# A change to a kernel

A Trainium2 kernel in Tile. Each change is traced through the code before it is run; then its result is given, and at the end why.

## The inputs

From the reference program:

~~~python
D_MODEL = 1024
BATCH = 1
SEQ = 512
DEPTH = 1
POOL_WINDOWS = (2, 4, 8, 16)
N_POOL_GROUPS = len(POOL_WINDOWS)
POOL_WIDTH = D_MODEL
POOL_GROUP = POOL_WIDTH // N_POOL_GROUPS
HEAD_DIM = 64
N_Q_HEADS = D_MODEL // HEAD_DIM
N_KV_HEADS = 2
GQA_GROUP = N_Q_HEADS // N_KV_HEADS
WINDOW = 128
BLOCK = 128
ROPE_DIM = HEAD_DIM // 4
ROPE_THETA = 500000.0
Q_WIDTH = N_Q_HEADS * HEAD_DIM
KV_WIDTH = N_KV_HEADS * HEAD_DIM
D_FF = 2816
CONV_WIDTH = 3
EPS = 1e-6
IN_WIDTH = POOL_WIDTH + Q_WIDTH + 2 * KV_WIDTH + 2 * D_MODEL
N_META = 16
GRID_W = 64
DN_HEADS = 4
DN_HEAD_DIM = 128
DN_WIDTH = DN_HEADS * DN_HEAD_DIM
DN_CHUNK = 64
CONV_W = 5
AT_Q_HEADS = 8
AT_KV_HEADS = 2
AT_HEAD_DIM = 64
AT_WIDTH = AT_Q_HEADS * AT_HEAD_DIM
AT_KV_WIDTH = AT_KV_HEADS * AT_HEAD_DIM
Q_BLOCK = 128
ROPE_THETA_2 = 10000.0
ROPE_AXIS_DIM = AT_HEAD_DIM // 2
D_FF_2 = 4 * D_MODEL
MIX_WIDTH = DN_WIDTH + AT_WIDTH
IN_COLS = 4 * DN_WIDTH + 4 * DN_HEADS + AT_WIDTH + 2 * AT_KV_WIDTH
def setup_inputs(seed=0):
    out = dict(first_inputs(seed))
    for name, value in second_inputs(seed + 1).items():
        if name != "x":
            out[name + "_2"] = value
    return out
def setup_inputs(seed=0):
    import zlib
    import numpy as np
    out = dict(_drawn_inputs(seed))
    spreads = {}
    factors = {'q_norm': 8.0,
     'k_norm': 8.0,
     'sinks': 53.69,
     'conv_b': 3.098,
     'dn_out_norm_2': 11.736,
     'q_norm_2': 24.29,
     'k_norm_2': 24.654,
     'norm_mix_pre_2': 2.869,
     'norm_mix_post_2': 4.116,
     'norm_mlp_pre_2': 15.132,
     'norm_mlp_post_2': 57.929}
    for name, (base, spread) in spreads.items():
        noise = np.random.default_rng([zlib.crc32(name.encode()), seed]).standard_normal(out[name].shape)
        drawn = base * np.exp(spread * noise) if base else spread * noise
        out[name] = __import__('jax').numpy.asarray(drawn.astype(out[name].dtype))
    for name, factor in factors.items():
        out[name] = (out[name] * factor).astype(out[name].dtype)
    return out
~~~

## The kernel

This version passes the check below. Parts that the changes do not touch are left out, as marked.

~~~python
from contextlib import ExitStack
import numpy as np
import concourse.bass as bass
import concourse.tile as tile
from concourse import mybir
F32 = mybir.dt.float32
F32R = mybir.dt.float32r
BF16 = mybir.dt.bfloat16
I32 = mybir.dt.int32
AF = mybir.ActivationFunctionType
ALU = mybir.AluOpType
AX = mybir.AxisListType
PSUM = bass.MemoryType.PSUM
P = 128
D = 1024
NT = 512
NM = 16
# ... lines 18 to 22 left out
def build(tc, I, O, dbg=None):
    nc = tc.nc
    V, S, G, T = nc.vector, nc.scalar, nc.gpsimd, nc.tensor
    es = ExitStack()
    cst = es.enter_context(tc.tile_pool(name="cst", bufs=1))
# ... lines 28 to 30 left out
    sm = es.enter_context(tc.tile_pool(name="sm", bufs=2))
# ... lines 32 to 43 left out
    def bank(name, tag="mm"):
        tag = banks["n"].get("is", {}).get(tag, tag)
        if tag not in banks["n"]:
            turn[tag] = turn.get(tag, 0) + 1
            tag = tag[turn[tag] % len(tag)]
        return banks["pool"].tile([P, 512], F32, name=name, tag=tag, bufs=banks["n"][tag])
# ... lines 50 to 62 left out
    def split(src, hi, lo, eng=None):
        S.copy(hi, src)
        (eng or V).tensor_tensor(lo, src, hi.bitcast(F32), ALU.subtract)
# ... lines 66 to 71 left out
        for _ in range(3):
# ... lines 73 to 89 left out
    at1 = at1_es.enter_context(tc.tile_pool(name="at1", bufs=1))
    ident = cst.tile([P, P], F32, name="ident")
# ... lines 92 to 108 left out
    def bcast(ap, shape):
        return ap.to_broadcast(list(shape))
    def norm_rows(acc, dim, name, meta=False, bc=None, tiles=range(4)):
# ... lines 112 to 131 left out
        if meta:
            dm = sm.tile([NM, NM], F32, name=f"dm_{name}", tag="dm", bufs=1)
            V.tensor_scalar(dm, ident[:NM, :NM], r[:NM, nt:n], None, ALU.mult)
            pm = bank(f"nm_{name}", "pv")
# ... lines 136 to 146 left out
        S.activation(hh, src, AF.Copy, scale=g)
        V.scalar_tensor_tensor(hl, src, g, hh.bitcast(F32), ALU.mult, ALU.subtract)
    def norm_cols(xs, gname, name):
        hs, ls = [], []
        acc = at(f"acc{name}", "acc")
        for k in range(KD):
            hh, hl = at(f"{name}h{k}", "Ah", F32R), at(f"{name}l{k}", "Al", F32R)
# ... lines 154 to 178 left out
    for k in range(KD):
        xt = at(f"x{k}", "X")
        nc.sync.dma_start(xt, I["xT"][:, k])
        hh, hl = at(f"h1h{k}", "Ah", F32R), at(f"h1l{k}", "Al", F32R)
# ... lines 183 to 211 left out
        for kq in range(4):
# ... lines 213 to 223 left out
        for kq in range(2):
# ... lines 225 to 288 left out
        S.activation(out, z, AF.Tanh, bias=hb[:, t:t + 1], scale=0.5)
# ... lines 290 to 310 left out
    def a1_s(n):
# ... lines 312 to 320 left out
        for hp in range(4):
            ps = bank(f"s{i}_{kv}_{hp}", "s")
            for j in range(2):
                h = hp * 2 + j
# ... lines 325 to 328 left out
            for j in range(2):
                h = hp * 2 + j
# ... lines 331 to 333 left out
        for h in range(8):
            S.activation(sb[:, h, :nk], sb[:, h, :nk], AF.Exp, bias=ng[:, h:h + 1], accum_out=dn[:, h:h + 1])
        V.tensor_tensor(es_, sink[:, hs], mx, ALU.subtract)
        S.activation(es_, es_, AF.Exp)
# ... lines 338 to 343 left out
    def a1_v(n):
# ... lines 345 to 350 left out
        for kt in kts:
            tok = i - 1 + kt
            c = (kt - k0) * P
            for par in range(2):
                ps = bank(f"pt{i}_{kv}_{kt}_{par}", "tu")
                for j in range(4):
                    T.transpose(ps[:, j * P:j * P + P], sb[:, 2 * j + par, c:c + P], ident)
                ph = at1.tile([P, 512], F32R, name=f"ph{i}_{kv}_{kt}_{par}", tag="ph", bufs=2)
                pl = at1.tile([P, 512], F32R, name=f"pl{i}_{kv}_{kt}_{par}", tag="pl", bufs=2)
                split(ps, ph, pl)
# ... lines 361 to 372 left out
    for g in range(4):
        pdh, pdl = [], []
        for t in (2 * g, 2 * g + 1):
            ps = proj_cols(I["w_u"][t], f"u{t}", h1h, h1l)
            u = at1.tile([P, 16 + NT], F32, name=f"pu{t}", tag="pu", bufs=3)
            G.memset(u[:, :16], 0.0)
# ... lines 379 to 381 left out
            while w < (2 << g):
                s2 = at1.tile([P, 16 + NT], F32, name=f"ps{t}_{w}", tag="pu", bufs=3)
                G.tensor_tensor(s2[:, w:], s[:, w:], s[:, :16 + NT - w], ALU.add)
                if 2 * w < (2 << g):
                    G.memset(s2[:, :w], 0.0)
# ... lines 387 to 390 left out
            V.scalar_tensor_tensor(pd, s[:, 16:], 1.0 / w, u[:, 16:], ALU.mult, ALU.subtract)
            V.tensor_tensor(pd[:, :n], s[:, 16:16 + n], invcnt[:, g, :n], ALU.mult)
            V.tensor_tensor(pd[:, :n], pd[:, :n], u[:, 16:16 + n], ALU.subtract)
            hh = at1.tile([P, NT], F32R, name=f"pdh{t}", tag="pdh", bufs=2)
            hl = at1.tile([P, NT], F32R, name=f"pdl{t}", tag="pdl", bufs=2)
            split(pd, hh, hl)
            pdh.append(hh)
            pdl.append(hl)
# ... lines 399 to 404 left out
        for d in range(2):
            t = 2 * g + d
            ps = bank(f"pm{t}")
# ... lines 408 to 410 left out
            a = at(f"ap{t}", "X")
            S.activation(a, ps, AF.Copy, scale=hps[:, t:t + 1])
# ... lines 413 to 416 left out
    for t in range(8):
        V.tensor_tensor(ap_[t], ap_[t], gat[t // 4][:, t % 4], ALU.add)
        hh, hl = at(f"mh{t}", "Ah", F32R), at(f"ml{t}", "Al", F32R)
        split(ap_[t], hh, hl)
        mh.append(hh)
        ml.append(hl)
    at1_es.close()
    x1 = []
    for t in range(8):
        ps = proj_cols(I["w_out"][t], f"wo{t}", mh, ml)
        xt = at(f"xr{t}", "X")
# ... lines 428 to 432 left out
    f1 = f1_es.enter_context(tc.tile_pool(name="f1", bufs=1))
# ... lines 434 to 437 left out
    def up_conv(t):
        nup[0] += 1
        ps = proj_cols(I["w_up"][t], f"up{t}", h2h, h2l, tag=("mm", "s", "mm", "t", "mm", "s", "u")[nup[0] % 7])
# ... lines 441 to 444 left out
        S.activation(y, u[:, 2:], AF.Identity, bias=vcol("conv_b", t), scale=vcol("conv_w", 88 + t))
# ... lines 446 to 448 left out
    for hf in range(2):
        sh, sl = [], []
        for j in range(11):
# ... lines 452 to 455 left out
            S.activation(th, yg, AF.Tanh, scale=0.5)
# ... lines 457 to 459 left out
            hl = f1.tile([P, NT], F32R, name=f"fl{t}", tag="fl", bufs=11)
            split(th, hh, hl, G)
            sh.append(hh)
            sl.append(hl)
# ... lines 464 to 466 left out
    f1_es.close()
    x2 = x1
    dump("x2", x2)
    if dbg == "b1":
        bank_es[0].close()
        es.close()
# ... lines 473 to 477 left out
    set_banks("ps2", **{t: 1 for t in "abcuxyzv"}, **{"is": {"mm": "abc", "s": "xyz", "pv": "v"}})
    p_es = ExitStack()
    dp = p_es.enter_context(tc.tile_pool(name="dp", bufs=1))
    a_es = ExitStack()
    a2 = a_es.enter_context(tc.tile_pool(name="a2", bufs=1))
# ... lines 483 to 491 left out
    G.memset(zero, 0.0)
# ... lines 493 to 497 left out
    V.tensor_reduce(accm[:, 0:NM], msq, AX.X, ALU.add)
    uh, ul = [], []
    for k in range(KD):
        g = vcol("norm_mix_pre", k)
        hh, hl = at(f"uh{k}", "Ah", F32R, NM + NT), at(f"ul{k}", "Al", F32R, NM + NT)
        scaled_split(mt[:, k], g, hh[:, :NM], hl[:, :NM])
        scaled_split(x2[k], g, hh[:, NM:], hl[:, NM:])
        uh.append(hh)
        ul.append(hl)
# ... lines 507 to 510 left out
    def proj_rows2(kvp):
# ... lines 512 to 514 left out
        pss = [bank(f"pa{kvp}_{i}", "sssu"[i] if kvp else ("mm", "mm", "mm", "u")[i]) for i in range(4)]
        if kvp:
            pss.append(bank("pa_m", "pv"))
        for kq in range(KD // kper):
            wh, wl = wload(I["w_aqkv"][4 * kvp + kq], WU, f"aqkv{kvp}_{kq}")
            for kk in range(kper):
                k = kq * kper + kk
                c = slice(kk * ncol, kk * ncol + ncol)
                for i, (t0, n) in enumerate(tl):
                    t = slice(t0, t0 + n)
                    mm3(pss[i][:n, :ncol], uh[k][:, t], ul[k][:, t], wh[:, c], wl[:, c], k == 0, k == KD - 1)
        for i, (t0, n) in enumerate(tl):
            S.activation(akv[:n, i] if kvp else aq[i][:n, :ncol], pss[i][:n, :ncol], AF.Copy, scale=ru[:n, i:i + 1])
# ... lines 528 to 530 left out
    for a in (0, 128, 256):
        G.memset(v2[:, :, a:a + 64], 0.0)
    def norm_rope2(E, pool, i0, ni, z, n, nh, w, scale, name):
        m = ni * nh
        qd = pool.tile([P, m, 2, 64], F32, name=f"qe{name}", tag=f"qe{m}", bufs=1)[:n]
        q0 = qd[:, :, 0]
        q4 = q0.rearrange("p (i h) d -> p i h d", i=ni)
        S.activation(q4, z, AF.Square)
        ss = sm.tile([P, 8], F32, name=f"ss2{name}", tag="ss")[:n, :m]
        V.tensor_reduce(ss, q0, AX.X, ALU.add)
        V.tensor_scalar(ss, ss, 1.0 / 64, EPS, ALU.mult, ALU.add)
        r = rsqrt(ss, m, f"2{name}", parts=n)
        if scale != 1.0:
            V.tensor_scalar(r, r, scale, None, ALU.mult)
        E.tensor_tensor(z, z, bcast(r.rearrange("p (i h) -> p i h", i=ni)[:, :, :, None], [n, ni, nh, 64]), ALU.mult)
        E.tensor_tensor(z, z, bcast(w[:n, None, None, :], [n, ni, nh, 64]), ALU.mult)
        if i0 is None:
            V.tensor_copy(q4, z)
        else:
            z6 = z.rearrange("p i h (a b f) -> p i h a b f", a=2, b=2)
            q6 = q4.rearrange("p i h (a b f) -> p i h a b f", a=2, b=2)
            for a in range(2):
                t1 = pool.tile([P, 2, ni, nh, 16], F32, name=f"rt2{name}", tag=f"rt2{m}", bufs=2)
                xa, xb = z6[:, :, :, a, 0], z6[:, :, :, a, 1]
                cs = bcast(tab[:, i0:i0 + ni, None, a * 16:a * 16 + 16], [P, ni, nh, 16])
                sn = bcast(tab[:, i0:i0 + ni, None, 32 + a * 16:48 + a * 16], [P, ni, nh, 16])
# ... lines 557 to 560 left out
                E.tensor_tensor(q6[:, :, :, a, 0], q6[:, :, :, a, 0], t1[:, 0], ALU.subtract)
                E.tensor_tensor(q6[:, :, :, a, 1], q6[:, :, :, a, 1], t1[:, 1], ALU.add)
        S.copy(qd[:, :, 1], q0)
        return qd.rearrange("p h a d -> p h (a d)")
    def kv_prep2():
        for i in range(5):
            n = toks[i][1]
            S.copy(vmid(v2, i, n), akv[:n, i, 128:256].rearrange("p (v d) -> p v d", d=64))
        kd = norm_rope2(V, a2, 0, 4, akv[:, :4, :128].rearrange("p i (h d) -> p i h d", d=64), P, 2, wqk2[:, 1], 1.0, "k")
        km = norm_rope2(V, a2, None, 1, akv[:NM, 4:, :128].rearrange("p i (h d) -> p i h d", d=64), NM, 2, wqk2[:, 1], 1.0, "m")
        for kv in range(2):
            ps = bank(f"k2t{kv}", "s")
            for i in range(4):
                T.transpose(ps[:, i * P:i * P + P], kd[:, i * 2 + kv], ident)
            split(ps, kh2[kv][:, :NT], kl2[kv][:, :NT])
        ps = bank("k2tm", "s")
        for kv in range(2):
            T.transpose(ps[:, kv * NM:kv * NM + NM], km[:, kv], ident[:NM, :NM])
        for kv in range(2):
            split(ps[:, kv * NM:kv * NM + NM], kh2[kv][:, NT:], kl2[kv][:, NT:])
    def proj528(w, name, M=P, tags=("mm", "mm")):
        wh, wl = wload(w, 8 * M, name)
        out = []
        for a in range(2):
            ps = bank(f"pd{a}_{name}", tags[a])[:M, :264]
            t = slice(a * 264, a * 264 + 264)
            for k in range(KD):
                c = slice(k * M, k * M + M)
# ... lines 589 to 596 left out
    rq = dp.tile([P, 4, 4], F32, name="rq")
    dns = [(h, w) for h in range(4) for w in "kqv"]
    DT = [("mm", "mm"), ("mm", "s"), ("mm", "mm"), ("s", "mm")]
    def dn_conv(n):
# ... lines 601 to 605 left out
        u = a2.tile([P, 532], F32, name=f"cu_{name}", tag="cu", bufs=2)
# ... lines 607 to 617 left out
        S.activation(y, u[:, c0 + 2:c0 + 2 + nn], AF.Copy, scale=vcol("conv_w_2", 24 + t))
        for j in (0, 1, 3, 4):
            V.scalar_tensor_tensor(y, u[:, c0 + j:c0 + j + nn], vcol("conv_w_2", 12 * j + t), y, ALU.mult, ALU.add)
        S.activation(u[:, c0:c0 + nn], y, AF.Tanh, scale=0.5)
        V.scalar_tensor_tensor(y, u[:, c0:c0 + nn], 1.0, y, ALU.add, ALU.mult)
        cv[n] = y
    def dn_rows(n):
# ... lines 625 to 628 left out
        if w == "v":
            ps = bank(f"tr_v{h}", "s")
            for c in range(4):
                T.transpose(ps[:, c * P:c * P + P], y[:, NM + c * P:NM + c * P + P], ident)
            pm = bank(f"trm_v{h}", "pv")
            T.transpose(pm[:NM, :P], y[:, :NM], ident)
            vt[h] = dp.tile([P, 4, P], F32, name=f"vt{h}", tag="vt", bufs=4)
            for c in range(4):
                S.activation(vt[h][:, c], ps[:, c * P:c * P + P], AF.Copy, scale=sk[h][:, c:c + 1])
            S.activation(vtm[:, h], pm[:NM, :P], AF.Copy, scale=sk[h][:NM, 4:5])
# ... lines 639 to 642 left out
        for a, x in ((0, k[:, NM:]), (5, y)):
            ps = bank(f"tr_{a}{h}", "su"[a // 5])
            sq = at(f"lq{a}{h}", "sq")
            for c in range(4):
                s = slice(c * P, c * P + P)
                T.transpose(ps[:, s], x[:, s], ident)
            for c in range(4):
                s = slice(c * P, c * P + P)
                S.activation(sq[:, s], ps[:, s], AF.Square, scale=0.5, accum_out=t[:, a + c:a + c + 1])
            if a == 0 and h < 2:
                kt[h] = kts0[:, h]
                S.copy(kt[h], ps)
        pm = bank(f"trm_k{h}", "pv")
        T.transpose(pm[:NM, :P], k[:, :NM], ident)
        S.copy(ktm[:, h], pm[:NM, :P])
        S.activation(sq[:NM, :P], ktm[:, h], AF.Square, scale=0.5, accum_out=t[:NM, 4:5])
# ... lines 659 to 662 left out
        V.tensor_scalar(rq[:, :, h], r[:, 5:9], 0.5 * P ** -0.5, None, ALU.mult)
        V.scalar_tensor_tensor(t[:, :5], r[:, :5], 0.25, r[:, :5], ALU.mult, ALU.mult)
        b = beta.rearrange("p c (d h) -> p c d h", d=2)[:, :, :, h]
        V.tensor_tensor(b, b, bcast(t[:, :5, None], [P, 5, 2]), ALU.mult)
    proj_rows2(1)
    kv_prep2()
    pa, pb = proj528(I["w_ab"], "ab", M=16)
# ... lines 670 to 672 left out
    ab = a2.tile([P, 5, 16], F32, name="ab")
    V.memset(ab[:, 4], 0.0)
    ps = bank("abt", "pv")
    for c in range(4):
        T.transpose(ps[:, c * 16:c * 16 + 16], abT[:, NM + c * P:NM + c * P + P], ident[:16, :16])
    T.transpose(ps[:NM, 64:80], abT[:, :NM], ident[:16, :16])
    V.tensor_copy(ab[:, :4], ps[:, :64].rearrange("p (c e) -> p c e", c=4))
    V.tensor_copy(ab[:NM, 4], ps[:NM, 64:80])
    beta = dp.tile([P, 5, 8], F32, name="beta")
    S.activation(beta, ab[:, :, 0:8], AF.Tanh, scale=0.5)
    V.tensor_scalar(beta, beta, 0.5, 0.5, ALU.mult, ALU.add)
    gx, ge, gs, pl = (a2.tile([P, 5, 8], F32, name=f"g{n}") for n in "xesp")
    ga = a2.tile([P, 8], F32, name="ga")
    V.tensor_tensor(gx, ab[:, :, 8:16], bcast(dt_b[:, None, :], [P, 5, 8]), ALU.add)
    V.tensor_scalar(ge, gx, 0.0, 2.0, ALU.min, ALU.mult)
    V.tensor_tensor(ge, ge, gx, ALU.subtract)
    S.activation(ge, ge, AF.Exp)
# ... lines 690 to 698 left out
    V.tensor_scalar(gx, gx, 0.0, None, ALU.max)
    V.scalar_tensor_tensor(gx, pl, 2.0, gx, ALU.mult, ALU.add)
    S.activation(ga, a_log, AF.Exp)
    V.tensor_scalar(ga, ga, -1.0, None, ALU.mult)
    V.tensor_tensor(gx, gx, bcast(ga[:, None, :], [P, 5, 8]), ALU.mult)
    gr = a2.tile([P, 2, 4, 4], F32, name="gr")
    V.tensor_copy(gr, gx.rearrange("p c (d h) -> p d c h", d=2)[:, :, :4])
    grh, grl = (dp.tile([P, 2, 4, 4], F32R, name=f"gr{n}") for n in "hl")
    split(gr, grh, grl)
# ... lines 708 to 710 left out
    T.matmul(ps[:NM, 32:40], mask[0][:NM, :NM], gx[:NM, 4], start=True, stop=True)
# ... lines 712 to 714 left out
    egc = dp.tile([P, 2, 4, 4], F32, name="egc")
    egn = dp.tile([P, 2, 4, 4], F32, name="egn")
    gn = dp.tile([P, 2, 4, 4], F32, name="gn")
    V.tensor_scalar(gn, gc, -1.0, None, ALU.mult)
    S.activation(egc, gn, AF.Exp, scale=-1.0)
    V.tensor_scalar(egn, egc, -1.0, None, ALU.mult)
# ... lines 721 to 723 left out
    def a2_q(n):
        i, kv = items2[n]
        z = aq[i][:, kv * 256:kv * 256 + 256].rearrange("p (i h d) -> p i h d", i=1, d=64)
        qd = norm_rope2(G, dp, i, 1, z, P, 4, wqk2[:, 0], 0.125, f"q{i}_{kv}")
        ps = bank(f"q2t{i}_{kv}", "s")
        for j in range(4):
            T.transpose(ps[:, j * P:j * P + P], qd[:, j], ident)
        q = qst2[:, n % 2]
        S.copy(q, ps)
        V.tensor_tensor(q[64:128], ps[64:128], q[64:128].bitcast(F32), ALU.subtract)
        q2[n] = q
    sb2, pv2 = {}, {}
    def a2_scores(m):
# ... lines 737 to 742 left out
        for j in range(2):
            for hf in range(2):
                def piece(j=j, hf=hf):
                    ps = bank(f"s2{m}_{j}_{hf}", "s")[:, :264]
                    c = slice(hf * 264, hf * 264 + 264)
# ... lines 748 to 750 left out
                    V.tensor_tensor_reduce(sb[:, j, c], ps, bcast(zero, [P, 264]), 1.0, st[:, 0, j:j + 1] if hf else NEG,
                                           ALU.add, ALU.max, st[:, hf, j:j + 1])
                    if hf:
                        V.tensor_scalar(st[:, 2, j:j + 1], st[:, 1, j:j + 1], -1.0, None, ALU.mult)
                        S.activation(sb[:, j], sb[:, j], AF.Exp, bias=st[:, 2, j:j + 1], accum_out=st[:, 3, j:j + 1])
# ... lines 756 to 761 left out
    def a2_values(m):
# ... lines 763 to 769 left out
        for kt_ in range(5):
            def piece(kt_=kt_):
                nk = toks[kt_][1]
                ps = bank(f"p2t{m}_{kt_}", "s")[:, :256]
                for j in range(2):
                    T.transpose(ps[:nk, j * P:j * P + P], sb[:, j, kt_ * P:kt_ * P + nk], ident)
                p_ = dp.tile([P, 256], F32, name=f"p2{m}_{kt_}", tag="p2", bufs=4)[:nk]
                S.copy(p_, ps[:nk])
                T.matmul(pv, v2[:nk, kt_, a:a + 128], p_, start=par == 0 and kt_ == 0, stop=par == 1 and kt_ == 4)
            yield piece
    def a2_out(m):
        n, par = divmod(m, 2)
        if par:
            i, kv = items2[n]
            S.copy(aq[i][:, kv * 256:kv * 256 + 256], pv2[n])
    def a2_step(st):
        ps, pv = (list(a2_scores(st)) if st < 16 else []), (list(a2_values(st - 1)) if st else [])
# ... lines 787 to 798 left out
    V.tensor_copy(identb, ident)
    maskr = dp.tile([P, 2, P], F32R, name="maskr")
    S.copy(maskr.rearrange("p d i -> p (d i)"), mk2)
    V.tensor_scalar(maskb.rearrange("p d i -> p (d i)"), mk2, 1.0, -NEG, ALU.subtract, ALU.mult)
    aq = [at(f"aq{i}", "X") for i in range(4)]
    proj_rows2(0)
    def silu_z(h):
        ps = proj_cols(I["w_dn"][12 + h], f"z{h}", [u[:, NM:] for u in uh], [u[:, NM:] for u in ul])
        z = a2.tile([P, NT], F32, name=f"sz{h}", tag="sz", bufs=1)
        V.tensor_tensor(z, ps, rubc[:, NM:], ALU.mult)
        th = at(f"zt{h}", "sq")
        S.activation(th, z, AF.Tanh, scale=0.5)
        V.scalar_tensor_tensor(z, th, 1.0, z, ALU.add, ALU.mult)
        nc.sync.dma_start(szd[h], z)
    def dn_z(n):
        if n in ZAT:
            silu_z(ZAT.index(n))
    skewed(12, dn_conv, dn_rows, dn_z)
    prio3 = tc.cur_priority
    tc.cur_priority = prio3 + A2P
    a2_q(0)
    for st in range(17):
        if st % 2 == 0 and st < 14:
            a2_q(st // 2 + 1)
        a2_step(st)
    tc.cur_priority = prio3
# ... lines 825 to 836 stand in the diff
    gl = dp.tile([P, 2, 4, 4], F32, name="gl")
    ew = d2.tile([P, 2, 4, 4], F32, name="ew")
    egl = d2.tile([P, 2, 4, 4], F32, name="egl")
    bew = d2.tile([P, 2, 4, 4], F32, name="bew")
# ... lines 841 to 852 stand in the diff
            T.matmul(pq[:, s], kT[h][:, sk], qT[h][:, s], start=True, stop=True)
# ... lines 854 to 860 stand in the diff
                T.matmul(pg[:, c * P:c * P + P], bcast(g[:, d, c, h:h + 1], [P, P]), maskr[:, d], start=False, stop=n == 1 and c == 3)
        last = P - 1 if d == 0 else 0
        V.tensor_copy(gl[:, d, :, h], c4(pg)[:, :, last])
        em = at(f"mT{nm}", "Al")
        for c in range(4):
            s = slice(c * P, c * P + P)
            S.activation(em[:, s], pg[:, s], AF.Exp, bias=gn[:, d, c, h:h + 1])
        mT[h, d] = em
    def g_dir(h, d):
        pk, pq = gram[h]
        nm = f"{h}_{d}"
        m_ = mT[h, d]
        qk_ = at(f"qkd{nm}", "Ah")
        V.tensor_tensor(qk_, pq, m_, ALU.mult)
        qkd[h, d] = qk_
# ... lines 876 to 886 stand in the diff
        V.tensor_tensor(dgm, bcast(ident[:NM, None, :NM], [NM, 8, NM]), bcast(gcm[:, :, None], [NM, 8, NM]), ALU.mult)
        T.matmul(pm[:NM, 128:256], ones[:NM, :NM], dgm.rearrange("p a i -> p (a i)"), start=True, stop=True)
        gb = pm[:NM, 128:256].rearrange("p (a i) -> p a i", a=8)
        V.tensor_tensor(ewm, gb[:, :, NM - 1], gcm, ALU.subtract)
        dm = dgm
        S.activation(ewm, ewm, AF.Exp)
        V.tensor_tensor(ewm, ewm, beta[:NM, 4], ALU.mult)
        V.tensor_tensor(dm, gb, bcast(gcm[:, :, None], [NM, 8, NM]), ALU.subtract)
        V.tensor_scalar(dm, dm, 0.0, None, ALU.min)
# ... lines 896 to 963 stand in the diff
            pt = bank(f"kr{h}", "ua"[hp])
            for c in range(4):
                T.transpose(pt[:, c * P:c * P + P], kT[h][:, NM + c * P:NM + c * P + P], ident)
# ... lines 967 to 979 stand in the diff
        um = d2.tile([NM, P], F32, name=f"um{h}_{d}", tag="um", bufs=2)
        V.tensor_scalar(um, pt[:NM, 128:256], ewm[:, a:a + 1], None, ALU.mult)
        T.matmul(pt[:, 256:384], ktm[:, h], um, start=True, stop=True)
        SS[h, d] = ssl[d][:, h]
        S.copy(SS[h, d], pt[:, 256:384])
    def inv_start(h):
# ... lines 986 to 992 stand in the diff
        if l == 0:
            Y[h, d] = at(f"Y{h}_{d}", "X" if h < 2 else "Al")
        if l < 2:
            V.transpose(Y[h, d], x_)
            return
        pt = bank(f"yt{h}_{d}", tag4(h, d))
        for c in range(4):
            s = slice(c * P, c * P + P)
            T.transpose(pt[:, s], x_[:, s], ident)
        S.copy(Y[h, d], pt)
    bts = {}
    def inv_b(h, d, l):
        nm = f"{h}_{d}_{l}"
        al = d2.tile([P, NT], F32, name=f"al{nm}", tag="cx", bufs=4)
        G.tensor_tensor(c4(al), c4(mT[h, d]), bcast(mlev[d][l][:, None, :], [P, 4, P]), ALU.mult)
        pb = bank(f"lb{nm}", tag4(h, d))
        for c in range(4):
            s = slice(c * P, c * P + P)
            T.matmul(pb[:, s], al[:, s], X[h, d][:, s], start=True, stop=True)
        bt = at(f"bt{nm}", "sq")
        S.copy(bt, pb)
        bts[h, d] = bt
    def inv_x(h, d, l):
        x_, y_, bt = X[h, d], Y[h, d], bts[h, d]
        px = bank(f"lx{h}_{d}_{l}", tag4(h, d))
        for c in range(4):
            s = slice(c * P, c * P + P)
            if l < 2:
                T.matmul(px[:, s], y_[:, s], bt[:, s], start=True, stop=True)
            else:
# ... lines 1023 to 1028 stand in the diff
    def slot(k):
        turns2[k] += 1
        return csl[k][:, turns2[k] % csl[k].shape[1]]
    def chain(h, d, st, pc):
        c = st if d == 0 else 3 - st
        s = slice(c * P, c * P + P)
        s_ = SS[h, d]
        q = [pc[:, j * P:j * P + P] for j in range(4)]
        mm = [T.matmul(q[0], kT[h][:, NM + c * P:NM + c * P + P], s_, start=True, stop=True)]
        r_ = slot("r")
        V.scalar_tensor_tensor(r_, q[0], egn[:, d, c, h:h + 1], vt[h][:, c], ALU.mult, ALU.add)
        mm.append(T.matmul(q[1], Y[h, d][:, s], r_, start=True, stop=True))
        vn = slot("vn")
        if st < 3:
            w_ = slot("w")
            V.tensor_scalar(w_, q[1], bew[:, d, c, h:h + 1], None, ALU.mult)
        S.activation(vn, q[1], AF.Copy, scale=beta[:, c, d * 4 + h:d * 4 + h + 1])
        if st < 3:
            mm.append(T.matmul(q[2], kt[h][:, s], w_, start=True, stop=True))
        mm.append(T.matmul(q[3], qT[h][:, s], s_, start=True, stop=True))
        mm.append(T.matmul(q[0], qkd[h, d][:, s], vn, start=True, stop=True))
        if st < 3:
            V.scalar_tensor_tensor(s_, s_, egl[:, d, c, h:h + 1], q[2], ALU.mult, ALU.add)
        o = O_[h][:, s]
        t = o if st < 2 else slot("o")
        S.activation(t, q[3], AF.Copy, scale=egq[:, d, c, h:h + 1])
        if st > 1:
            G.tensor_tensor(o, o, t, ALU.add)
        t = slot("o")
        S.activation(t, q[0], AF.Copy, scale=rq[:, c, h:h + 1])
        G.tensor_tensor(o, o, t, ALU.add)
        return mm
    mixh, mixl, zt = [None] * 8, [None] * 8, {}
    def finish(hp, cs):
        nm = f"{hp}_{cs.start}"
        hc = [(hh, c) for hh in range(2) for c in range(2)]
        o_ = [c4(O_[2 * hp + hh])[:, cs][:, c] for hh, c in hc]
        sq = at(f"oq{nm}", "sq").rearrange("p (a i) -> p a i", a=4)
        t = sm.tile([P, 4], F32, name=f"os{nm}", tag="os")
        for a in range(4):
            S.activation(sq[:, a], o_[a], AF.Square, scale=P ** -0.5, accum_out=t[:, a:a + 1])
        V.tensor_scalar(t, t, EPS, None, ALU.add)
        r = rsqrt(t, 4, f"o{nm}", fam="o")
        V.tensor_scalar(r, r, 0.5, None, ALU.mult)
        pt = bank(f"ot{nm}", "v").rearrange("p (h c i) -> p h c i", h=2, c=2)
        for a, (hh, c) in enumerate(hc):
            S.activation(o_[a], o_[a], AF.Copy, scale=r[:, a:a + 1])
            T.transpose(pt[:, hh, c], o_[a], ident)
        for hh in range(2):
            h = 2 * hp + hh
            z = zt[h, cs == OUTER]
            V.scalar_tensor_tensor(z, pt[:, hh], vcol("dn_out_norm", 0), z, ALU.mult, ALU.mult)
            split(z, c4(mixh[h])[:, cs], c4(mixl[h])[:, cs], G)
        if dbg is not None and "dn" in O:
            for hh in range(2):
                h = 2 * hp + hh
                nc.sync.dma_start(c4(O["dn"][h * P:h * P + P])[:, cs], zt[h, cs == OUTER])
    OUTER, INNER = slice(0, 4, 3), slice(1, 3)
    def attention_part():
        for t in range(4, 8):
            mixh[t] = d4.tile([P, NT], F32R, name=f"xh{t}")
            mixl[t] = at(f"xl{t}", "Al", F32R)
# ... lines 1091 to 1118 stand in the diff
    for h in range(2, 4):
        O_[h] = d2.tile([P, NT], F32, name=f"O{h}", tag="cx", bufs=4)
    for a in range(4):
        for j, cs in enumerate((INNER, OUTER)):
            zt[a, j] = z2[:, a, j] if a < 2 else dp.tile([P, 256], F32, name=f"zz{a}_{j}", tag="p2", bufs=4)
            zt[a, j] = zt[a, j].rearrange("p (c i) -> p c i", c=2)
            nc.sync.dma_start(zt[a, j], c4(szd[a])[:, cs])
        mixh[a] = dp.tile([P, NM + NT], F32R, name=f"xh{a}", tag="k2", bufs=4)[:, :NT]
    for a in range(2):
        xl = dp.tile([P, 2, NM + NT], F32R, name=f"xl{a}", tag="sb2", bufs=2)
        mixl[2 * a], mixl[2 * a + 1] = xl[:, 0, :NT], xl[:, 1, :NT]
    for st in range(4):
        for h in range(2):
            for d in range(2):
                chain(h, d, st, bank(f"ca{h}_{d}_{st}", "cu"[d]))
    finish(0, INNER)
    finish(0, OUTER)
    order2 = (1, 2, 0, 3)
    atags = {1: "xy", 2: "za", 0: "bc", 3: "uv"}
    cols2 = [slice(0, NT), slice(NT, D)]
    pss, nmm = {}, {}
    def wout2(k, name="", free=None):
# ... lines 1141 to 1145 left out
        for j, c in enumerate(cols2):
            split(raw[:, c], free[0][j], free[1][j], G)
# ... lines 1148 to 1152 left out
    def mix_mm(w, k, i, hv):
# ... lines 1154 to 1156 left out
        t = slice(i * P, i * P + P)
# ... lines 1158 to 1165 left out
    h3 = [at(f"h3{t}", "X") for t in range(8)]
# ... lines 1167 to 1169 left out
    for st in range(4):
        for h in range(2, 4):
            for d in range(2):
                mms += chain(h, d, st, bank(f"ca{h}_{d}_{st}", "abcu"[h % 2 * 2 + d]))
# ... lines 1174 to 1181 left out
    for n, m in enumerate(fill):
# ... lines 1183 to 1188 left out
    def mix_norm(i):
        for hv in range(2):
            S.activation(at(f"mq{i}_{hv}", "bc"), pss[i, hv], AF.Square, scale=D ** -0.5, accum_out=ssm[:, i, hv:hv + 1])
        t = dp.tile([P, 1], F32, name=f"ms{i}", tag="ms", bufs=2)
        V.scalar_tensor_tensor(t, ssm[:, i, 0:1], EPS, ssm[:, i, 1:2], ALU.add, ALU.add)
        r = rsqrt(t, 1, f"m{i}", fam="m", pool=dp)
        for hv in range(2):
            m = at(f"mr{i}_{hv}", "sq")
            S.activation(m, pss[i, hv], AF.Copy, scale=r)
            pt = bank(f"mt{i}_{hv}", atags[i][hv])
            for j in range(4):
                T.transpose(pt[:, j * P:j * P + P], m[:, j * P:j * P + P], ident)
            for j in range(4):
                x = h3[hv * 4 + j][:, i * P:i * P + P]
                V.scalar_tensor_tensor(x, pt[:, j * P:j * P + P], vcol("norm_mix_post", hv * 4 + j), x, ALU.mult, ALU.add)
# ... lines 1204 to 1209 left out
    w1h = d2.tile([P, 2, NT], F32R, name="w1h", tag="x", bufs=2)
    w2l = dp.tile([P, 2, NT], F32R, name="w2l", tag="kts", bufs=1)
    w2h = [d2.tile([P, NT], F32R, name=f"w2h{j}", tag="cx", bufs=4) for j in range(2)]
# ... lines 1213 to 1223 left out
    d_es.close()
    p_es.close()
    f_es = ExitStack()
    f2 = f_es.enter_context(tc.tile_pool(name="f2", bufs=1))
# ... lines 1228 to 1231 left out
    def relu2(t, ps):
# ... lines 1233 to 1237 left out
        split(s_, sh[t], sl[t])
    wts = [wload(I["w_up2"][t], WU, f"up2{t}") for t in range(3)]
    pss = [bank(f"up2{t}", "xyz"[t]) for t in range(3)]
    for cs in (INNER, OUTER):
        for (wh, wl), ps in zip(wts, pss):
            for k in range(KD):
                w = slice(k * P, k * P + P)
# ... lines 1245 to 1247 left out
    set_banks("ps3", mm=8)
# ... lines 1249 to 1251 left out
    def h3_rows(i, hv):
        ps = bank(f"h3r{i}_{hv}")
        for t in range(4):
            T.transpose(ps[:, t * P:t * P + P], h3[hv * 4 + t][:, i * P:i * P + P], ident)
        c = slice(hv * NT, hv * NT + NT)
        S.copy(h3r[:, i, c], ps)
# ... lines 1258 to 1260 left out
    def finish_rows(i, hv, ps):
        c = cols2[hv]
        V.tensor_tensor(fo[:, i, c], ps, fo[:, i, c], ALU.add)
        S.activation(at(f"foq{i}_{hv}", "sq"), fo[:, i, c], AF.Square, scale=D ** -0.5, accum_out=ssf[:, i, hv:hv + 1])
        (V if i == 3 and hv else G).tensor_tensor(fo[:, i, c], fo[:, i, c], gpost[:, c], ALU.mult)
# ... lines 1266 to 1273 left out
    for p_, (k0, nk, kl) in enumerate(PASSES):
# ... lines 1275 to 1287 left out
        pss = [[bank(f"wd2{p_}_{i}_{hv}", "mm") for hv in range(2)] for i in range(4)]
        def part(w, j, i, hv):
            t, c = slice(i * P, i * P + P), cols2[hv]
# ... lines 1291 to 1298 left out
        for i in range(4):
            for hv in range(2):
# ... lines 1301 to 1303 left out
                if p_ == 0:
                    S.copy(f_, pss[i][hv])
# ... lines 1306 to 1309 left out
    f_es.close()
    bank_es[0].close()
    es.close()
# ... lines 1313 to 1319 left out
    for _ in range(4):
# ... lines 1321 to 1341 left out
def cols(v):
    return v.reshape(-1, P).T
def wtiles(w):
    k, n = w.shape
    return np.ascontiguousarray(w.reshape(k // P, P, n // P, P).transpose(2, 1, 0, 3).reshape(n // P, P, k))
def layout(inp):
    f = np.float32
    A = {}
    A["ident"] = np.eye(P, dtype=f)
    A["xT"] = np.ascontiguousarray(inp["x"][0].T.reshape(8, P, NT).transpose(1, 0, 2))
    A["pos"] = np.ascontiguousarray(inp["positions"].reshape(4, P).T)
    vec = np.zeros((P, NVEC), f)
    for n in ("attn_norm", "b_gate", "pool_scale", "ffn_norm", "conv_b", "conv_w"):
        c = cols(inp[n][0].reshape(-1))
        vec[:, VEC[n]:VEC[n] + c.shape[1]] = c
    ic = np.zeros((4, 16), f)
    for g in range(4):
        ic[g] = f(1) / np.minimum(np.arange(16) + 1, 2 << g).astype(f)
    vec[:, VEC["invcnt"]:VEC["invcnt"] + 64] = ic.reshape(1, 64)
    for n in ("norm_mix_pre", "norm_mix_post", "norm_mlp_pre", "dn_out_norm"):
        c = cols(inp[n + "_2"][0].reshape(-1))
        vec[:, VEC[n]:VEC[n] + c.shape[1]] = c
    c = cols(inp["conv_w_2"][0].reshape(-1))
    vec[:, VEC["conv_w_2"]:VEC["conv_w_2"] + 60] = c
    A["vec"] = vec
    i = np.arange(P)[:, None]
    j = np.arange(P)[None]
    mask = np.concatenate([np.where(j > i, 0, NEG), np.where(j <= i, 0, NEG)], 1).astype(f)
    freq = (500000.0 ** (-np.arange(0, 16, 2) / 16)).astype(f)
    wqk = np.concatenate([inp["q_norm"], inp["k_norm"]], 1)
    A["c1"] = np.concatenate([mask, np.broadcast_to(freq, (P, 8)), np.broadcast_to(wqk, (P, 128)),
                              np.broadcast_to(inp["sinks"], (P, 16))], 1).astype(f)
    w = inp["w_in"][0]
    units = []
    for cb in range(2):
        wc = w[:, 1024 + cb * 512:1024 + cb * 512 + 512].reshape(4, 2, P, 512)
        units.append(wc.transpose(0, 2, 1, 3).reshape(4, P, 1024))
    wc = w[:, 2048:2304].reshape(2, 4, P, 256)
    units.append(wc.transpose(0, 2, 1, 3).reshape(2, P, 1024))
    A["w_qkv"] = np.ascontiguousarray(np.concatenate(units, 0))
    A["w_u"] = wtiles(w[:, :1024])
    A["w_gate"] = wtiles(w[:, 2304:])
    wp = inp["w_pool"][0].reshape(4, 2, P, 2, P).transpose(0, 3, 2, 1, 4)
    A["w_pool"] = np.ascontiguousarray(wp.reshape(2, 4, P, 256).transpose(0, 2, 1, 3).reshape(2, P, 1024))
    A["w_out"] = wtiles(inp["w_out"][0])
    A["w_up"] = wtiles(inp["w_up"][0])
    A["w_down"] = wtiles(inp["w_down"][0])
    A["metaT"] = np.ascontiguousarray(inp["meta_tokens_2"].T.reshape(8, P, 16).transpose(1, 0, 2))
    w = inp["w_in_2"][0]
    A["w_dn"] = wtiles(w[:, :2048])
    A["w_ab"] = np.ascontiguousarray(w[:, 2048:2064].reshape(8, P, 16).transpose(1, 0, 2).reshape(P, 128))
    wq = w[:, 2064:2576].reshape(4, 2, P, 512).transpose(0, 2, 1, 3).reshape(4, P, 1024)
    wkv = w[:, 2576:2832].reshape(2, 4, P, 256).transpose(0, 2, 1, 3).reshape(2, P, 1024)
    A["w_aqkv"] = np.ascontiguousarray(np.concatenate([wq, wkv], 0))
    A["w_out2"] = np.ascontiguousarray(inp["w_out_2"][0].reshape(8, P, D))
    A["w_up2"] = wtiles(inp["w_up_2"][0])
    A["w_down2"] = np.ascontiguousarray(inp["w_down_2"][0].reshape(32, P, D))
    A["gpost"] = np.ascontiguousarray(np.broadcast_to(inp["norm_mlp_post_2"], (P, D)))
    tri = [(j >= i), (j <= i)]
    ms = [tri[0], tri[1]]
    for d in range(2):
        for l in (16, 32, 64):
            lo_, up_ = (i, j) if d == 0 else (j, i)
# ... lines 1405 to 1411 stand in the diff
    tab = np.concatenate([np.cos(ang.astype(np.float64)), np.sin(ang.astype(np.float64))], 1).astype(f)
    tab = tab.reshape(4, P, 64).transpose(1, 0, 2).reshape(P, 256)
    bc = np.broadcast_to
    wqk2 = np.concatenate([inp["q_norm_2"], inp["k_norm_2"]], 1)
# ... lines 1416 to 1422 stand in the diff
    from concourse.bass_utils import run_bass_kernel_spmd
    arrays = {"in_" + k: a for k, a in layout({k: np.asarray(v) for k, v in inputs.items()}).items()}
    nc = bacc.Bacc("TRN2", target_bir_lowering=False, num_devices=1)
    I = {k[3:]: nc.dram_tensor(k, a.shape, mybir.dt.from_np(a.dtype), kind="ExternalInput").ap() for k, a in arrays.items()}
    O = {"out": nc.dram_tensor("out_0", (4, P, D), F32, kind="ExternalOutput").ap()}
    with tile.TileContext(nc, schedule_with_timeline_sim=True) as tc:
        build(tc, I, O)
    r = run_bass_kernel_spmd(nc, [arrays], core_ids=[0])
    return r.results[0]["out_0"].reshape(1, NT, D)
~~~

## The check

Each version is built for the chip and then run in the instruction-level simulator with its race detector on. The run must end, and the outputs must be finite and agree with the reference within bounds. A version can fail by a data race, a semaphore race, a deadlock, NaN or inf, wrong values, a read of memory that it has not written, or a refusal by the build. The simulator fills memory that was never written with NaN and refuses most reads of bytes that still belong to an earlier tile. Tile gives a tile its slot at its first write; tiles of one tag take their slots in the order in which the code first writes them, while other ready work may be reordered; a deadlock over slots is found when the kernel is built.

## Change 1, to the kernel above

~~~diff
--- before.py
+++ after.py
@@ -825,12 +825,12 @@
     a_es.close()
     d_es = ExitStack()
     d2 = d_es.enter_context(tc.tile_pool(name="d2", bufs=1))
-    c3 = d2.tile([P, 920], F32, name="c3")
+    c3 = d2.tile([P, 936], F32, name="c3")
     nc.scalar.dma_start(c3, I["c3"])
     mlev = [[c3[:, (d * 3 + l) * P:(d * 3 + l) * P + P] for l in range(3)] for d in range(2)]
     blk1 = c3[:, 768:896]
     dmask = c3[:, 896:904]
-    d16 = c3[:, 904:920]
+    e2 = c3[:, 904:936].rearrange("p (s d) -> p s d", d=2)
     esel = [wp.tile([P, 8, P], F32R, name=f"esel{a}", tag="wh", bufs=3) for a in range(2)]
     s_es = ExitStack()
     d3 = s_es.enter_context(tc.tile_pool(name="d3", bufs=1))
@@ -841,12 +841,15 @@
     mT, qkd, X, Y, SS = {}, {}, {}, {}, {}
     def cb(t):
         return t.rearrange("p (c b i) -> p c b i", c=4, b=8)
-    NI = (24, 16)
-    cc = [d3.tile([P, NI[d], 16], F32, name=f"cc{d}") for d in range(2)]
-    xc = [d2.tile([P, NI[d], 16], F32, name=f"xc{d}") for d in range(2)]
+    NI = 12
+    XW = NI * 16 + 16
+    cc = [d3.tile([P, 2, NI, 16], F32, name=f"cc{p}") for p in range(2)]
+    xc = [d3.tile([P, 2 * XW + 32], F32, name=f"xc{p}") for p in range(2)]
     gram = {}
+    def gtag(h):
+        return "abcu" if h < 2 else "cu"
     def g_mm(h):
-        pk, pq = bank(f"kk{h}", "mm"), bank(f"kq{h}", "mm")
+        pk, pq = bank(f"kk{h}", gtag(h)), bank(f"kq{h}", gtag(h))
         for c in range(4):
             s, sk = slice(c * P, c * P + P), slice(NM + c * P, NM + c * P + P)
             T.matmul(pk[:, s], kT[h][:, sk], kT[h][:, sk], start=True, stop=True)
@@ -854,7 +857,7 @@
         gram[h] = pk, pq
     def g_decay(h, d):
         nm = f"{h}_{d}"
-        pg = bank(f"gb{nm}", "u" if h and d == 0 else "mm")
+        pg = bank(f"gb{nm}", gtag(h))
         T.matmul(c4(pg), identb, bcast(maskb[:, d, None, :], [P, 4, P]), start=True, stop=False)
         for c in range(4):
             for n, g in enumerate((grl, grh)):
@@ -876,11 +879,11 @@
         for c in range(4):
             s = slice(c * P, c * P + P)
             V.scalar_tensor_tensor(m_[:, s], pk[:, s], beta[:, c, d * 4 + h:d * 4 + h + 1], m_[:, s], ALU.mult, ALU.mult)
-        cx = d2.tile([P, NT], F32, name=f"cx{nm}", tag="cx", bufs=4)
+        cx = d3.tile([P, NT], F32, name=f"cx{nm}", tag="gx", bufs=2)
         G.tensor_tensor(cb(cx), cb(m_), bcast(dmask[:, None, :, None], [P, 4, 8, 16]), ALU.mult)
-        V.tensor_reduce(cc[d][:, h * 4:h * 4 + 4], cx.rearrange("p (c b i) -> p c i b", c=4, b=8), AX.X, ALU.add)
+        V.tensor_reduce(cc[h // 2][:, d, h % 2 * 4:h % 2 * 4 + 4], cx.rearrange("p (c b i) -> p c i b", c=4, b=8), AX.X, ALU.add)
     def meta_chunk():
-        pm = bank("mg", "u")
+        pm = bank("mg", "abcu")
         dgm = d3.tile([NM, 8, NM], F32, name="dgm")
         for h in range(4):
             T.matmul(pm[:NM, h * NM:h * NM + NM], kT[h][:, :NM], kT[h][:, :NM], start=True, stop=True)
@@ -896,68 +899,12 @@
         S.activation(dm, dm, AF.Exp)
         V.tensor_tensor(dm, dm, bcast(maskr[:NM, 0, :NM].bitcast(F32)[:, None], [NM, 8, NM]), ALU.mult)
         V.tensor_tensor(dm, dm, bcast(beta[:NM, 4, :, None], [NM, 8, NM]), ALU.mult)
-        V.memset(cc[0][:, 16:24], 0.0)
-        for d in range(2):
-            V.tensor_tensor(cc[0][:NM, 16 + d * 4:20 + d * 4], pm[:NM, :64].rearrange("p (h i) -> p h i", h=4),
-                            dm[:, d * 4:d * 4 + 4], ALU.mult)
+        for p in range(2):
+            G.memset(cc[p][:, :, 8:], 0.0)
+            for d in range(2):
+                V.tensor_tensor(cc[p][:NM, 0, 8 + d * 2:10 + d * 2], pm[:NM, p * 32:p * 32 + 32].rearrange("p (h i) -> p h i", h=2),
+                                dm[:, d * 4 + p * 2:d * 4 + p * 2 + 2], ALU.mult)
     ewm = d2.tile([NM, 8], F32, name="ewm")
-    for h in range(5):
-        for d in range(2):
-            if h < 4:
-                g_decay(h, d)
-        if h < 4:
-            g_mm(h)
-        for d in range(2):
-            if h > 0:
-                g_dir(h - 1, d)
-    meta_chunk()
-    rng = [[slice(j + 1, 16) for j in range(16)], [slice(0, j) for j in range(16)]]
-    order = [[15 - s for s in range(16)], list(range(16))]
-    chl, sub = {}, {}
-    def subst_split(d):
-        ni = NI[d]
-        ch = d3.tile([P, ni, 16], F32R, name=f"ch{d}")
-        cl = d3.tile([P, ni, 16], F32R, name=f"cl{d}")
-        split(cc[d], ch, cl)
-        chl[d] = [t.rearrange("p a i -> p (a i)") for t in (ch, cl)]
-        sub[d] = (cc[d], d3.tile([P, ni], F32, name=f"sx{d}"))
-        j = order[d][0]
-        V.tensor_copy(xc[d][:, :, j], bcast(d16[:, j:j + 1], [P, ni]))
-    arj = {}
-    def subst_row(s, d):
-        j, ni = order[d][s], NI[d]
-        ch, cl = chl[d]
-        pr = bank(f"ar{d}_{j}", "mm")[:, :ni * 16]
-        T.matmul(pr, esel[j // 8][:, j % 8], cl, start=True, stop=False)
-        T.matmul(pr, esel[j // 8][:, j % 8], ch, start=False, stop=True)
-        a = d3.tile([P, ni * 15], F32, name=f"arr{d}_{j}", tag=f"arr{d}", bufs=2)[:, :ni * s]
-        a = a.rearrange("p (a i) -> p a i", a=ni)
-        S.copy(a, pr.rearrange("p (a i) -> p a i", a=ni)[:, :, rng[d][j]])
-        arj[d, s] = a
-    def subst_step(s, d):
-        j = order[d][s]
-        pt, sx = sub[d]
-        V.tensor_tensor(pt[:, :, :s], xc[d][:, :, rng[d][j]], arj[d, s], ALU.mult)
-        V.tensor_reduce(sx, pt[:, :, :s], AX.X, ALU.add)
-        V.tensor_scalar(xc[d][:, :, j], sx, -1.0, d16[:, j:j + 1], ALU.mult, ALU.add)
-    for j in (14, 1, 13, 2, 12, 3, 11, 4, 10, 5, 9, 6, 8, 7, 15, 0):
-        S.activation(esel[j // 8][:, j % 8], blk1, AF.Copy, scale=d16[:, j:j + 1])
-    for d in range(2):
-        subst_split(d)
-    for s in range(1, 17):
-        for d in range(2):
-            if s < 16:
-                subst_row(s, d)
-            if s > 1:
-                subst_step(s - 1, d)
-    egq = egc
-    V.tensor_tensor(egq, egc, bcast(rq[:, None], [P, 2, 4, 4]), ALU.mult)
-    V.tensor_tensor(ew, gl, gn, ALU.add)
-    S.activation(ew, ew, AF.Exp)
-    S.activation(egl, gl, AF.Exp)
-    V.tensor_tensor(bew, ew, beta[:, :4].rearrange("p c (d h) -> p d c h", d=2), ALU.mult)
-    s_es.close()
-    d4 = d_es.enter_context(tc.tile_pool(name="d4", bufs=1))
     def k_rows(hp):
         kts = d2.tile([P, 2, NT], F32, name=f"kts{hp}", tag="x", bufs=2)
         for h in (2 * hp, 2 * hp + 1):
@@ -967,13 +914,13 @@
             kt[h] = kts[:, h % 2]
             S.copy(kt[h], pt)
     def tag4(h, d):
-        return ("abcu", "abab")[h // 2][h % 2 * 2 + d]
+        return "ab"[d]
     O_ = {}
     ssl = [at(f"ssl{d}", t).rearrange("p (h v) -> p h v", h=4) for d, t in enumerate(("acc", "bc"))]
     def meta_state(h, d):
         a = d * 4 + h
         pt = bank(f"mx{h}_{d}", tag4(h, d))
-        T.transpose(pt[:NM, :NM], xc[0][:NM, 16 + a], ident[:NM, :NM])
+        T.transpose(pt[:NM, :NM], xc[h // 2][:NM, (8 + d * 2 + h % 2) * 16:(9 + d * 2 + h % 2) * 16], ident[:NM, :NM])
         ym = d2.tile([NM, NM], F32, name=f"ym{h}_{d}", tag="ym", bufs=4)
         V.tensor_copy(ym, pt[:NM, :NM])
         T.matmul(pt[:NM, 128:256], ym, vtm[:, h], start=True, stop=True)
@@ -986,7 +933,7 @@
         x_ = d2.tile([P, 2, NT], F32, name=f"X{h}", tag="x", bufs=2)
         for d in range(2):
             X[h, d] = x_[:, d]
-            G.tensor_tensor(cb(X[h, d]), bcast(xc[d][:, h * 4:h * 4 + 4, None, :], [P, 4, 8, 16]),
+            G.tensor_tensor(cb(X[h, d]), bcast(xc[h // 2][:, d * XW + h % 2 * 64:d * XW + h % 2 * 64 + 64].rearrange("p (c i) -> p c i", i=16)[:, :, None], [P, 4, 8, 16]),
                             bcast(dmask[:, None, :, None], [P, 4, 8, 16]), ALU.mult)
     def inv_t(h, d, l):
         x_ = X[h, d]
@@ -1023,6 +970,81 @@
                 T.matmul(px[:, s], bt[:, s], y_[:, s], start=True, stop=True)
         t = x_ if l < 2 else y_
         V.tensor_tensor(t, t, px, ALU.subtract)
+    def inverses(hp):
+        ins_ = [(h, d) for h in (2 * hp, 2 * hp + 1) for d in range(2)]
+        for a in ins_:
+            inv_t(*a, 0)
+        for l in range(3):
+            for g in (ins_[:2], ins_[2:]):
+                for a in g:
+                    inv_b(*a, l)
+                for a in g:
+                    inv_x(*a, l)
+            if l < 2:
+                for a in ins_:
+                    inv_t(*a, l + 1)
+        return ins_
+    def tail_cols(t, s):
+        x = XW - 16 + s
+        return t[:, 16 - s:16 - s + 2 * x].rearrange("p (d x) -> p d x", d=2)[:, :, :NI * 16].rearrange("p d (a i) -> p d a i", i=16)[:, :, :, :s]
+    def one_col(t, s):
+        x = XW - 15 + 2 * s
+        return t[:, 15 - s:15 - s + 2 * x].rearrange("p (d x) -> p d x", d=2)[:, :, :NI * 16].rearrange("p d (a i) -> p d a i", i=16)[:, :, :, 0]
+    def subst(p):
+        ch, cl = (d3.tile([P, 2, NI, 16], F32R, name=f"c{n}{p}") for n in "hl")
+        split(cc[p], ch, cl)
+        xp, sx = cc[p], d3.tile([P, 2, NI], F32, name=f"sx{p}")
+        V.tensor_copy(one_col(xc[p], 0), bcast(e2[:, 0, :, None], [P, 2, NI]))
+        rows = {}
+        def row(s):
+            pr = bank(f"ar{p}_{s}", gtag(2 * p))
+            for d, j in enumerate((15 - s, s)):
+                n = NI * 16
+                o = pr[:, d * XW:d * XW + n]
+                for k, c in enumerate((cl, ch)):
+                    T.matmul(o, esel[j // 8][:, j % 8], c[:, d].rearrange("p a i -> p (a i)")[:, :n], start=k == 0, stop=k == 1)
+            rows[s] = pr
+        def step(s):
+            V.tensor_tensor(xp[:, :, :, :s], tail_cols(xc[p], s), tail_cols(rows[s], s), ALU.mult)
+            V.tensor_reduce(sx, xp[:, :, :, :s], AX.X, ALU.add)
+            V.tensor_tensor(one_col(xc[p], s), bcast(e2[:, s, :, None], [P, 2, NI]), sx, ALU.subtract)
+        row(1)
+        for s in range(1, 16):
+            if s < 15:
+                row(s + 1)
+            step(s)
+    def g_pair(p):
+        for h in range(2 * p, 2 * p + 3):
+            if h < 2 * p + 2:
+                for d in range(2):
+                    g_decay(h, d)
+                g_mm(h)
+            if h > 2 * p:
+                for d in range(2):
+                    g_dir(h - 1, d)
+    for j in (14, 1, 13, 2, 12, 3, 11, 4, 10, 5, 9, 6, 8, 7, 15, 0):
+        S.activation(esel[j // 8][:, j % 8], blk1, AF.Copy, scale=e2[:, j, 1:2])
+    g_pair(0)
+    meta_chunk()
+    subst(0)
+    for h in range(2):
+        inv_start(h)
+    inverses(0)
+    g_pair(1)
+    subst(1)
+    for h in range(4):
+        for d in range(2):
+            meta_state(h, d)
+    for h in (2, 3):
+        inv_start(h)
+    egq = egc
+    V.tensor_tensor(egq, egc, bcast(rq[:, None], [P, 2, 4, 4]), ALU.mult)
+    V.tensor_tensor(ew, gl, gn, ALU.add)
+    S.activation(ew, ew, AF.Exp)
+    S.activation(egl, gl, AF.Exp)
+    V.tensor_tensor(bew, ew, beta[:, :4].rearrange("p c (d h) -> p d c h", d=2), ALU.mult)
+    s_es.close()
+    d4 = d_es.enter_context(tc.tile_pool(name="d4", bufs=1))
     csl = {"r": dp.tile([P, 4, P], F32, name="csr", tag="dg", bufs=2), "vn": dp.tile([P, 4, P], F32, name="csv", tag="dg", bufs=2),
            "w": d4.tile([P, 3, P], F32, name="csw"), "o": d4.tile([P, 4, P], F32, name="cso")}
     turns2 = {"r": 0, "vn": 0, "w": 0, "o": 0}
@@ -1091,28 +1113,8 @@
         for i in range(4):
             for t in range(4):
                 split(aq[i][:, t * P:t * P + P], mixh[4 + t][:, i * P:i * P + P], mixl[4 + t][:, i * P:i * P + P], G)
-    def inverses(hp):
-        ins_ = [(h, d) for h in (2 * hp, 2 * hp + 1) for d in range(2)]
-        for h in (2 * hp, 2 * hp + 1):
-            inv_start(h)
-        for a in ins_:
-            inv_t(*a, 0)
-        for l in range(3):
-            for g in (ins_,) if hp == 0 else (ins_[:2], ins_[2:]):
-                for a in g:
-                    inv_b(*a, l)
-                for a in g:
-                    inv_x(*a, l)
-            if l < 2:
-                for a in ins_:
-                    inv_t(*a, l + 1)
-        return ins_
-    for h in range(4):
-        for d in range(2):
-            meta_state(h, d)
     for h in range(2):
         O_[h] = d4.tile([P, NT], F32, name=f"O{h}")
-    inverses(0)
     inverses(1)
     k_rows(1)
     z2 = d2.tile([P, 2, 2, 256], F32, name="zz", tag="x", bufs=2)
@@ -1405,7 +1407,8 @@
             ms.append((i // (2 * l) == j // (2 * l)) & (lo_ // l % 2 == 0) & (up_ // l % 2 == 1))
     blk = (i // 16 == j // 16)
     dmask = (i // 16 == np.arange(8)[None])
-    d16 = (i % 16 == np.arange(16)[None])
+    d16 = (i % 16 == np.arange(16)[None]).astype(f)
+    d16 = np.stack([d16[:, ::-1], d16], 2).reshape(P, 32)
     t = np.arange(NT)
     fr = (10000.0 ** (-np.arange(16) / 16)).astype(f)
     ang = np.concatenate([(t // 64).astype(f)[:, None] * fr, (t % 64).astype(f)[:, None] * fr], 1)
@@ -1416,7 +1419,7 @@
     A["c2"] = np.ascontiguousarray(np.concatenate(
         [m.astype(f) for m in ms[:2]] + [tab, bc(wqk2, (P, 128)),
          bc(inp["a_log_2"].reshape(1, 8), (P, 8)), bc(inp["dt_bias_2"].reshape(1, 8), (P, 8))], 1))
-    A["c3"] = np.ascontiguousarray(np.concatenate([m.astype(f) for m in ms[2:]] + [blk.astype(f), dmask.astype(f), d16.astype(f)], 1))
+    A["c3"] = np.ascontiguousarray(np.concatenate([m.astype(f) for m in ms[2:]] + [blk.astype(f), dmask.astype(f), d16], 1))
     return A
 def kernel(**inputs):
     import concourse.bacc as bacc
~~~

### Trace

1. The diff, in order:
- `c3` grows from 920 to 936 columns; `d16` becomes `e2`, a [P,16,2] view of columns 904:936.
- `cc` and `xc` are regrouped by head pair. `cc{p}` is [P,2,12,16]; `xc{p}` is [P,448], moved from `d2` to `d3`.
- `gtag` puts gram, decay and row banks on "abcu" (h<2) or "cu".
- `cx` moves to `d3` tag "gx", bufs=2; the reduce target is re-indexed.
- `meta_chunk` takes "abcu" and fills slots 8..11 of both `cc`.
- The old order, row copies `arr` and substitution are removed.
- `tag4` becomes "ab"[d]; `meta_state` and `inv_start` read the new `xc`.
- `tail_cols`, `one_col`, `subst`, `g_pair` and a new call order are added; `inverses` moves up, without its `inv_start` calls and always in groups of one head; the old calls up to `inverses(0)` go or move.
- The host builds the 32 columns.

2. Host layout. `np.stack([d16[:, ::-1], d16], 2).reshape(P, 32)` gives column 2s = d16[:,15-s] and 2s+1 = d16[:,s]. Then `e2[:, s, 0]` is the one-hot for j=15-s and `e2[:, s, 1]` for j=s. `esel` uses `e2[:, j, 1:2]`, the same value as old `d16[:, j:j+1]`. Width: 6·128+128+8+32 = 936, equal to the tile.

3. `tail_cols(t, s)`, x=192+s. Does the odd slicing land on the right columns? d=0 starts at 16-s, so block a gives a·16+16-s .. a·16+15. d=1 starts at 16-s+192+s = 208 = XW, so it gives 208+a·16+0..s-1. For s=1: end 401; s=7: d=0 starts at 9, end 407; s=15: start 1, end 415. All are inside 448 and inside a 512-column bank. These are the old ranges `slice(j+1,16)` with j=15-s and `slice(0,j)` with j=s.

4. `one_col`, x=193+2s. d=0 is 15-s+16a; d=1 starts at 15-s+193+2s = 208+s. At s=0 the columns are 15 and 208; at s=15 they are 0 and 223 and the slice ends at 446 ≤ 448. The 192-element cut always fits, because x≥193.

5. Unwritten reads. `xc` has gaps at 192..207 and from 400 up. The `[:, :, :, :s]` cut of `tail_cols` reads at most column 191 for d=0 and 208+176+14=398 for d=1, in `xc` and in the bank. Step s reads only the s columns that `one_col` wrote for 0..s-1. `inv_start` reads d·208+(h%2)·64 for 64 columns, all below 192 within the block. The gaps stay unread.

6. Who fills `cc`? `g_dir` writes slots 0..7 of both d for h=2p, 2p+1. `meta_chunk` clears `cc[p][:, :, 8:]` for both p, then writes rows :NM of d=0, slot 8+2d+(h%2). Its source columns p·32..p·32+31 are heads 2p and 2p+1, and its dm index d·4+p·2 matches. `meta_state` reads slot 8+d·2+h%2 at d=0, the same item. The zero slots of d=1 solve to the identity. `meta_chunk` runs before `subst(0)` and `subst(1)`, so nothing is missing.

7. PSUM groups in `row(s)`: two groups share a bank, at columns 0..191 and 208..399. Does the second start ruin the first? The d loop is outer, so the d=0 pair (cl, then ch) is finished when d=1 starts. The Trainium skill's PSUM page says that `first_mm` clears the written-bits of the bank and leaves the data. The first group is no longer accumulating, so its sums stand.

8. Operands of `step(s)`: the multiply has one SBUF and one PSUM input, both [P,2,12,s]; output is `cc[p]`, fp32. `split(cc[p], ch, cl)` has read it earlier, and Tile orders that write-after-read. The reduce gives [P,2,12]; the last op is e2 − sx, equal to the old −sx + d16. GpSimd touches only SBUF: among others `cc`, `xc`, `X`, `cx`. No illegal operand appears.

9. Banks, pair 0. The "abcu" turn starts at index 1: gb0_0=b, gb0_1=c, kk0=u, kq0=a, gb1_0=b, gb1_1=c, kk1=u, kq1=a. kk1 waits for `g_dir(0, ...)`, written later in the code, but those Vector ops need only kk0, kq0, mT[0,d] and their own tiles. No edge returns to kk1. mg takes b, rows take c,u,a,b and so on, each freed by its step.

10. Banks, pair 1, two slots: gb2_0=u, gb2_1=c, kk2=u, kq2=c, gb3_0=u, gb3_1=c. Can gb3_0 block for ever? It waits for kk2, whose last reader is `g_dir(2,1)`. That needs mT[2,0] and mT[2,1], produced from gb2, already released. It also needs "gx" (two slots, freed by each reduce) and "Ah". None needs gb3. Next kk3=u, kq3=c. Rows alternate u,c: row 3 needs row 1's bank, which step(1) has released. No cycle forms.

11. Inverses on "ab"[d]: a group is one head, d=0,1. pb takes a and b, copied to `bt`; px takes a and b, freed by the subtraction. The l=2 transposes take a,b,a,b with a copy after each. No tile is held across a later need.

12. SBUF tags. "x" order is X0,X1,X2,X3,kts1,zz,w1h, as before. X2 waits for `inverses(0)`, which uses nothing from X2. "Al": eight mT, then Y2 and Y3 once `inverses(0)` is done with mT[0..1], as before. "cx" now serves only al, two at a time, then O2 and O3, then w2h0 and w2h1. `esel` is written earlier, holds two of three "wh" slots, and no printed weight load stands before its last use.

13. Lifetime of `d3`: the last readers of `xc` are the `meta_state` calls and `inv_start(2)`, `inv_start(3)`; all stand before `s_es.close()`. `d4` tiles come after it, and nothing before the close needs `d4`. Names such as `inverses` and `kt` are defined before their calls.

14. Space. New `d3`: cc 3072, xc 3584, dgm 512, gx 4096, ch/cl 6144, sx 192, about 17600 bytes. `d2` loses xc (2560) and gains 64. Phase: old d2 + 15104. The old `d4` phase printed: csw 1536, cso 2048, O 4096, xh 8192 = 15872 over the old `d2`. The new `d3` phase stays under a peak that already fitted, even with small padding, and the `d4` phase shrinks.

15. Removed waits: the row copies on ScalarE go, so Vector reads the bank directly. Matmul to read and read to next writer are Tile dependencies. The `egq`, `ew`, `egl`, `bew` block follows all of `g_decay`, so `gl` is complete; `egc` is not read between.

16. Weighing: no fault was found. The riskiest new access is the two-direction skewed view in `tail_cols`/`one_col`, closed by 16-s+x = 208 and 15-s+x = 208+s. Second is the two-bank rotation "cu", closed by `g_dir(2)` needing nothing from gb3. Later uses of the "mm" rotation in left-out lines are not visible. The forecast is a pass.

Verdict before the run: it passes the check (chance of passing: 86 in 100).

### Result

The version passed the check.

## Why change 1 passed

A near version read memory that it had not written, or went out of bounds:

~~~text
RuntimeError: Attempt to read data for psum tensor ar0_1_9110 (id: 439) accessed memory that's potentially conflicting with
  - gb1_1_9020 (line 49, 
~~~

From that version to this one:

~~~diff
--- before.py
+++ after.py
@@ -1000,5 +1000,5 @@
             pr = bank(f"ar{p}_{s}", gtag(2 * p))
             for d, j in enumerate((15 - s, s)):
-                n = (NI, 8)[d] * 16
+                n = NI * 16
                 o = pr[:, d * XW:d * XW + n]
                 for k, c in enumerate((cl, ch)):
~~~

The easiest place to break is the second direction of the row bank. `tail_cols(rows[s], s)` reads `NI` = 12 items in each direction. For d=1 these start at column `XW` = 208 and reach 208+176+s-1: column 384 at s=1 and 398 at s=15. The bank must therefore be written up to there before `step(s)` reads it.

`n = NI * 16` keeps this right. Both directions get 192 columns, 0..191 and 208..399, and the gap 192..207 is never read.

The near version had `n = (NI, 8)[d] * 16`, so d=1 got only 128 columns, 208..335. Items 8..11 of that direction were still read; at s=1 they are columns 336, 352, 368 and 384. The message names `ar0_1` as reading bytes that still belong to `gb1_1`. The "abcu" turn puts `gb1_1` on c, and `ar0_1` on c after `mg` took b, so the pair fits.

The deciding rule comes from the message and the check's terms: most reads of bytes that still belong to an earlier tile are refused, the Vector read of `rows[s]` among them. The source of the bank's rows was covered: `G.memset(cc[p][:, :, 8:], 0.0)` fills slots 8..11, and with the full `n` the matmuls carry the zeros of d=1 into the bank. The other factor of the product, `xc[p]`, is written by `one_col` for all 12 items of both directions.

On a chip. No chip run of this version is shown, and a pass in the simulator leaves that open.

The trace in hindsight. Step 5 decided it: the bank read stops at column 398 for d=1, and step 7 gives the written range 208..399. Step 6 adds that the extra slots of d=1 are zeroed. The recounts agree, the 17600 and 15872 bytes of step 14 included. 

Step 12 rested on the slot count of "Al" behind `at`, which is not printed. Step 15's claim that `egc` has no reader in between can be checked in the printed lines and the diff, and it holds. The pass shows that the two-bank "cu" rotation of step 10 builds without a cycle and that the `d3` phase fits.

To carry over. When one strided view reads several groups of a PSUM bank at once, compare for each group the last column read with the last column its matmuls write. Do so above all where one group has fewer meaningful items than the view covers.
